# A change to a kernel

A Trainium2 kernel in Tile. Each change is traced through the code before it is run; then its result is given, and at the end why.

## The inputs

From the reference program:

~~~python
D_MODEL = 1024
BATCH = 1
SEQ = 512
DEPTH = 2
N_A_LAYERS = DEPTH // 2
N_B_LAYERS = DEPTH - N_A_LAYERS
EPS = 1e-6
NEG_INF = -1e30
GDN_QK_HEADS = 8
GDN_V_HEADS = 16
GDN_HEAD_DIM = 128
GDN_QK_DIM = GDN_QK_HEADS * GDN_HEAD_DIM
GDN_V_DIM = GDN_V_HEADS * GDN_HEAD_DIM
GDN_CONV_DIM = 2 * GDN_QK_DIM + GDN_V_DIM
GDN_IN_DIM = GDN_CONV_DIM + GDN_V_DIM + 2 * GDN_V_HEADS
GDN_CONV_WIDTH = 4
GDN_CHUNK = 64
SWA_Q_HEADS = 16
SWA_KV_HEADS = 4
SWA_GROUP = SWA_Q_HEADS // SWA_KV_HEADS
SWA_HEAD_DIM = 64
SWA_WINDOW = 128
SWA_BLOCK = 128
REL_BUCKETS = 32
REL_MAX_DISTANCE = 128
D_FF = 2816
FFN_CONV_WIDTH = 3
kernel_name = 'hybrid_gdn_swa_yoco'
_drawn_inputs = setup_inputs
def setup_inputs(seed: int = 0) -> dict:
    key = jax.random.key(seed)
    ks = jax.random.split(key, 24)
    f32 = jnp.float32
    def nrm(k, shape, scale):
        return jax.random.normal(k, shape, f32) * scale
    def gain(k, shape):
        return 1.0 + 0.02 * jax.random.normal(k, shape, f32)
    dt = jnp.exp(jax.random.uniform(ks[5], (N_A_LAYERS, GDN_V_HEADS), f32,
                                    minval=math.log(1e-3), maxval=math.log(1e-1)))
    return {
        'x': nrm(ks[0], (BATCH, SEQ, D_MODEL), 1.0),
        'a_norm_w': gain(ks[1], (N_A_LAYERS, D_MODEL)),
        'a_w_in': nrm(ks[2], (N_A_LAYERS, D_MODEL, GDN_IN_DIM), D_MODEL ** -0.5),
        'a_conv_w': nrm(ks[3], (N_A_LAYERS, GDN_CONV_WIDTH, GDN_CONV_DIM), GDN_CONV_WIDTH ** -0.5),
        'a_a_log': jnp.log(jax.random.uniform(ks[4], (N_A_LAYERS, GDN_V_HEADS), f32,
                                              minval=1.0, maxval=16.0)),
        'a_dt_bias': dt + jnp.log(-jnp.expm1(-dt)),
        'a_out_norm_w': gain(ks[6], (N_A_LAYERS, GDN_HEAD_DIM)),
        'a_w_out': nrm(ks[7], (N_A_LAYERS, GDN_V_DIM, D_MODEL), GDN_V_DIM ** -0.5),
        'kv_norm_w': gain(ks[8], (D_MODEL,)),
        'w_kv': nrm(ks[9], (D_MODEL, 2 * SWA_KV_HEADS * SWA_HEAD_DIM), D_MODEL ** -0.5),
        'b_norm_w': gain(ks[10], (N_B_LAYERS, D_MODEL)),
        'b_w_q': nrm(ks[11], (N_B_LAYERS, D_MODEL, SWA_Q_HEADS * SWA_HEAD_DIM), D_MODEL ** -0.5),
        'b_sinks': nrm(ks[12], (N_B_LAYERS, SWA_Q_HEADS), 0.5),
        'b_w_o': nrm(ks[13], (N_B_LAYERS, SWA_Q_HEADS * SWA_HEAD_DIM, D_MODEL),
                     (SWA_Q_HEADS * SWA_HEAD_DIM) ** -0.5),
        'rel_bias_table': nrm(ks[14], (REL_BUCKETS, SWA_Q_HEADS), 0.5),
        'ffn_norm_w': gain(ks[15], (DEPTH, D_MODEL)),
        'ffn_w_up': nrm(ks[16], (DEPTH, D_MODEL, 2 * D_FF), D_MODEL ** -0.5),
        'ffn_conv_w': nrm(ks[17], (DEPTH, FFN_CONV_WIDTH, 2 * D_FF), FFN_CONV_WIDTH ** -0.5),
        'ffn_conv_b': nrm(ks[18], (DEPTH, 2 * D_FF), 0.02),
        'ffn_w_down': nrm(ks[19], (DEPTH, D_FF, D_MODEL), D_FF ** -0.5),
        'final_norm_w': gain(ks[20], (D_MODEL,)),
    }
def setup_inputs(seed=0):
    import zlib
    import numpy as np
    out = dict(_drawn_inputs(seed))
    spreads = {}
    factors = {'a_out_norm_w': 4.357,
     'kv_norm_w': 8.0,
     'b_norm_w': 8.0,
     'b_sinks': 64.0,
     'ffn_norm_w': 2.879,
     'ffn_conv_b': 3.022,
     'final_norm_w': 8.722}
    for name, (base, spread) in spreads.items():
        noise = np.random.default_rng([zlib.crc32(name.encode()), seed]).standard_normal(out[name].shape)
        drawn = base * np.exp(spread * noise) if base else spread * noise
        out[name] = jnp.asarray(drawn.astype(out[name].dtype))
    for name, factor in factors.items():
        out[name] = (out[name] * factor).astype(out[name].dtype)
    return out
~~~

## The kernel

This version passes the check below. Parts that the changes do not touch are left out, as marked.

~~~python
from contextlib import ExitStack
import concourse.bass as bass
import concourse.tile as tile
from concourse import mybir
from concourse.masks import make_identity
from concourse._compat import with_exitstack
F32 = mybir.dt.float32
F32R = mybir.dt.float32r
BF16 = mybir.dt.bfloat16
AF = mybir.ActivationFunctionType
ALU = mybir.AluOpType
AX = mybir.AxisListType
PSUM = bass.MemoryType.PSUM
DRAM = bass.MemoryType.DRAM
P = 128
T = 512
NC = T // P
D = 1024
KD = D // P
EPS = 1e-6
NEG = -1e30
HQK = 8
# ... lines 23 to 28 stand in the diff
    tc: tile.TileContext,
    x,
    a_norm_w,
    a_w_in,
# ... lines 33 to 52 left out
):
    nc = tc.nc
    V, S, G, PE, SP = nc.vector, nc.scalar, nc.gpsimd, nc.tensor, nc.sync
    cp = ctx.enter_context(tc.tile_pool(name="const", bufs=1))
    dp = ctx.enter_context(tc.tile_pool(name="scratch", bufs=1, space=DRAM))
    cnt = [0]
    def nm(s):
        cnt[0] += 1
        return f"{s}_{cnt[0]}"
# ... lines 62 to 76 stand in the diff
        st = wpool.tile([P, 8, 256], F32, tag="stage", bufs=2, name=nm("stage"))
        SP.dma_start(
            st[:, :kt, :],
            w[r0 : r0 + kt * P, c0 : c0 + 256].rearrange("(k p) c -> p k c", p=P),
        )
        return st
    def cast(st, kt, half, m=P):
        hi = wpool.tile([P, 8, P], F32R, tag="whi", bufs=3, name=nm("whi"))
        lo = wpool.tile([P, 8, P], F32R, tag="wlo", bufs=3, name=nm("wlo"))
        src = st[:, :kt, half * P : half * P + m]
        S.copy(hi[:, :kt, :m], src)
        V.tensor_tensor(lo[:, :kt, :m], src, hi[:, :kt, :m].bitcast(F32), op=ALU.subtract)
        return hi, lo
# ... lines 90 to 98 stand in the diff
    def split_scaled(src, col, hi, lo):
        S.activation(hi[:], src, AF.Identity, scale=col)
# ... lines 101 to 107 stand in the diff
    make_identity(nc, ident[:])
    identr = const([P, P], F32R, s="identr")
    S.copy(identr[:], ident[:])
    ones = const([P, P], s="ones")
    V.memset(ones[:], 1.0)
    epsc = const([P, 1], s="eps")
    V.memset(epsc[:], EPS)
    onec = ones[:, 0:1]
# ... lines 116 to 122 stand in the diff
            SP.dma_start(st[r : r + k, :], ap)
            r += k
        ps = bank("g")
        PE.transpose(ps[:, :n], st[:n, :], ident[:n, :n])
        t = const([P, n], s=s)
        V.tensor_copy(t[:], ps[:, :n])
        return t
    norm_c = columns(
# ... lines 131 to 136 left out
        ],
        128,
        "normc",
    )
# ... lines 141 to 147 stand in the diff
        V.reciprocal(r[:], r[:])
        V.tensor_scalar(xs[c][:], xs[c][:], r[:, 0:1], None, op0=ALU.mult)
    xh, xl = [], []
    for k in range(KD):
# ... lines 152 to 158 stand in the diff
    win = a_w_in[0]
    QKV = 2 * HQK * P + HV * P
    gst = wpool.tile([P, 8, 256], F32, tag="stage", bufs=2, name=nm("gst"))
    G.memset(gst[:, :, 0:48], 0.0)
    c_b = QKV + HV * P
    SP.dma_start(gst[:, :, 0:16], win[:, c_b : c_b + 16].rearrange("(k p) c -> p k c", p=P))
    SP.dma_start(gst[:, :, 32:48], win[:, c_b + 16 : c_b + 32].rearrange("(k p) c -> p k c", p=P))
    gw = cast(gst, KD, 0, m=48)
    gps = bank("d")
    mm3(gps[:48, :], gw, KD, xh, xl, m=48)
    cw_c = columns([a_conv_w[0].rearrange("j (r c) -> (j r) c", c=P)], 128, "cwc")
    gp16 = const([48, 2], s="gp16")
    SP.dma_start(gp16[32:48, 0:1], a_a_log.rearrange("a h -> h a"))
    SP.dma_start(gp16[32:48, 1:2], a_dt_bias.rearrange("a h -> h a"))
# ... lines 173 to 187 stand in the diff
    for c in range(NC):
        cs = slice(c * P, (c + 1) * P)
        V.tensor_tensor_scan(R[32:48, cs], ones[32:48, 0:P], sp_r[32:48, cs], 0.0, op0=ALU.mult, op1=ALU.add)
    for c in range(NC):
        cs = slice(c * P, (c + 1) * P)
# ... lines 193 to 202 stand in the diff
    G.memset(sk[:], 0.0)
    G.affine_select(sk[:], sk[:], pattern=[[-1, 16]], compare_op=ALU.not_equal, fill=1.0, base=0, channel_multiplier=1)
# ... lines 205 to 227 stand in the diff
    beta_t, gc_t, gd_t = hc(gt[:, :, 0:16]), hc(gt[:, :, 32:48]), hc(gt[:, :, 64:80])
    ngc = const([P, 16, NC], s="ngc")
    V.tensor_scalar(ngc[:], gc_t, -1.0, None, op0=ALU.mult)
    egc = const([P, 16, NC], s="egc")
    S.activation(egc[:], gc_t, AF.Exp)
    negegc = const([P, 16, NC], s="negegc")
    V.tensor_scalar(negegc[:], egc[:], -1.0, None, op0=ALU.mult)
    egd = const([P, 16, NC], s="egd")
    S.activation(egd[:], gd_t, AF.Exp)
    gl16 = const([P, 16, NC], s="gl16")
# ... lines 238 to 251 stand in the diff
    nk = const([P, 8, NC], s="nk")
    rk2 = const([P, 8, NC], s="rk2")
    brk = const([P, 16, NC], s="brk")
    kap = const([P, 16, NC], s="kap")
# ... lines 256 to 287 stand in the diff
        V.tensor_scalar(
            sse[:, a, pr, :], pss[:, 0:8].rearrange("p (i c) -> p i c", i=2), EPS, None, op0=ALU.add
# ... lines 290 to 296 stand in the diff
        for i in range(2):
            hs = slice(4 * g + 2 * i, 4 * g + 2 * i + 2)
            V.tensor_tensor(
                brk[:, hs, :],
                beta_t[:, hs, :],
                rk2[:, 2 * g + i : 2 * g + i + 1, :].to_broadcast([P, 2, NC]),
                op=ALU.mult,
            )
            V.tensor_tensor(kap[:, hs, :], brk[:, hs, :], egd[:, hs, :], op=ALU.mult)
        nts, dts = [], []
        for i in range(2):
            kT = k2[i]
            pk = bank("g")
            for c in range(NC):
                cs = slice(c * P, (c + 1) * P)
                PE.matmul(pk[:, cs], kT[:, cs], kT[:, cs], start=True, stop=True)
            for j in range(2):
# ... lines 314 to 329 stand in the diff
                        nd[g, hh, :, b, :, :].rearrange("n s c -> s n c"),
# ... lines 331 to 387 stand in the diff
                tv,
                N[:, s, s + 1 : 32].unsqueeze(2).to_broadcast([64, n, m]),
                Tm[:, s : s + 1, 0:m].to_broadcast([64, n, m]),
                op=ALU.mult,
            )
            V.tensor_tensor(Tm[:, s + 1 : 32, 0:m], Tm[:, s + 1 : 32, 0:m], tv, op=ALU.subtract)
        SP.dma_start(td[g].rearrange("h n b s c -> (h n b) s c"), Tm[:])
        for b in range(4):
            bs = slice(32 * b, 32 * b + 32)
            SP.dma_start(
                Xg[bs, :, :].rearrange("p h (n j) -> p (h n) j", n=NC)[:, :, bs],
# ... lines 399 to 548 stand in the diff
        for j in range(2):
            V.scalar_tensor_tensor(
                fs[:, :, j, :],
                sse[:, 1, 2 * g : 2 * g + 2, :],
                P * EPS,
                fs[:, :, j, :],
                op0=ALU.mult,
                op1=ALU.add,
            )
        S.activation(f_c[:, hs, :], f_c[:, hs, :], AF.Sqrt)
        V.reciprocal(f_c[:, hs, :], f_c[:, hs, :])
    def z_group(g):
        for i in range(2):
            st = load_stage(win, 0, 8, QKV + 512 * g + 256 * i)
            for j in range(2):
                h = 4 * g + 2 * i + j
# ... lines 565 to 614 stand in the diff
        SP.dma_start(x3, x[0, :, m * P : (m + 1) * P].rearrange("(c p) e -> p c e", p=P))
# ... lines 616 to 624 stand in the diff
            m = 2 * m2 + j
            ps = bank("d")
# ... lines 627 to 638 stand in the diff
                V.tensor_tensor(acc[:], acc[:], sq[:], op=ALU.add)
        return acc
    def rstd_rows(h):
        acc = square_sum(h)
        ps = bank("g")
        PE.matmul(ps[:], ones[:], acc[:], start=True, stop=True)
        r = r2("rstd")
        S.activation(r[:], ps[:], AF.Sqrt, bias=epsc[:, 0:1], scale=1.0 / D)
        V.reciprocal(r[:], r[:])
        return r
    def normed(h, off):
# ... lines 650 to 656 stand in the diff
    def ffn(l, h, last=False):
        wup, wdn = ffn_w_up[l], ffn_w_down[l]
        uh, ul = normed(h, NFFN + 8 * l)
        rs = rstd_rows(h)
        def tap(j, t):
            i = j * 2 * NF + t
            return fcw[l][:, i : i + 1] if i < 128 else onw_c[:, 4 * l + i - 128 : 4 * l + i - 127]
        def up(w, t, tag):
# ... lines 665 to 668 left out
            acc = r2(tag)
            b = CB + 2 * NF * l + t
            S.activation(acc[:], u[:], AF.Identity, bias=norm_c[:, b : b + 1], scale=tap(2, t))
            for d in (1, 2):
                V.scalar_tensor_tensor(
                    acc[:, d:], u[:, : T - d], tap(2 - d, t), acc[:, d:], op0=ALU.mult, op1=ALU.add
                )
            return acc
        for t0, t1 in ((0, 12), (12, 22)):
            gh, gl = [], []
# ... lines 679 to 685 stand in the diff
                    b = up(cast(sv, 8, j), NF + t + j, "va")
                    V.tensor_tensor(b[:], a[:], b[:], op=ALU.mult)
                    split(b[:], gp[:, j, :], lp[:, j, :])
                    gh.append(gp[:, j, :])
                    gl.append(lp[:, j, :])
            ku = (t1 - t0) // 2
            for m2 in range(KD // 2):
                sts = [load_stage(wdn, (t0 + u * ku) * P, ku, 256 * m2) for u in range(2)]
                for j in range(2):
                    m = 2 * m2 + j
                    ps = bank("d")
# ... lines 697 to 703 stand in the diff
        wf = wpool.tile([P, D], F32, tag="whi", bufs=3, name=nm("wf"))
        SP.dma_start(wf[:], final_norm_w.rearrange("(a d) -> a d", a=1).to_broadcast([P, D]))
        acc = square_sum(h)
        ps = bank("g")
        for c in range(NC):
            PE.matmul(ps[:, c : c + 1], acc[:, c * P : (c + 1) * P], onec, start=True, stop=True)
# ... lines 710 to 712 left out
        for c in range(NC):
            for hf in range(2):
                pt = bank("d")
# ... lines 716 to 725 left out
    def bias_rows():
        SP.dma_start(sink[:], b_sinks[0:1, :].to_broadcast([P, 16]))
        V.tensor_scalar(nsink[:], sink[:], -1.0, None, op0=ALU.mult)
        oh_t = r2("u")
        SP.dma_start(oh_t[0:32, 0:P], onehot)
        SP.dma_start(oh_t[0:32, P : P + 16], rel_bias_table)
        rp = bank("d")
        PE.matmul(rp[0:16, 0:P], oh_t[0:32, P : P + 16], oh_t[0:32, 0:P], start=True, stop=True)
        rrow = r2("u")
# ... lines 735 to 746 stand in the diff
                G.memset(t[64:128, 0, :].bitcast(F32), 0.0)
        kxh, kxl = normed(h, NKV)
        rs = rstd_rows(h)
        for kv in range(2):
            st = load_stage(w_kv, 0, 8, 256 * kv)
            for i in range(2):
# ... lines 753 to 756 left out
                if kv == 0:
                    for j in range(2):
# ... lines 759 to 761 left out
                        hn_, hf_ = kbh[g][near, j, :], kbh[g][far, 1 - j, :]
                        S.copy(hn_, src)
                        S.copy(hf_, src)
                        V.tensor_tensor(kbl[g][near, j, :], src, hn_.bitcast(F32), op=ALU.subtract)
                        V.tensor_tensor(kbl[g][far, 1 - j, :], src, hn_.bitcast(F32), op=ALU.subtract)
                else:
# ... lines 768 to 779 stand in the diff
            if p % 2 == 0:
                stq[p // 2] = load_stage(b_w_q[0], 0, 8, 128 * p)
            bt = r2("u")
            b3 = bt[:].rearrange("p (j k) -> p j k", j=2)
            SP.dma_start(b3, toep[:, 2 * p : 2 * p + 2, 0:256])
            ps = bank("d")
# ... lines 786 to 788 left out
            qh, ql = r2("qh", F32R), r2("ql", F32R)
            split(qf[:], qh, ql)
            return qh, ql, b3
        def attend(p, qh, ql, b3):
            g = p // 2
            po = bank("p")
            for n in range(NC):
                ns = slice(n * P, (n + 1) * P)
                k0 = max(n - 1, 0) * P
                W = (n + 1) * P - k0
# ... lines 799 to 814 left out
                V.tensor_tensor(den, den, es, op=ALU.add)
                V.reciprocal(den, den)
                for j in range(2):
                    V.tensor_scalar(e3[:, j, :], e3[:, j, :], den[:, j : j + 1], None, op0=ALU.mult)
                pt = bank("g")
                nt = 2 * W // P
                for b in range(nt):
                    bs = slice(b * P, (b + 1) * P)
                    PE.transpose(pt[:, bs], e[:, bs], ident[:])
                pT = r2("hsq")
# ... lines 825 to 840 stand in the diff
        ah, al, at = [], [], []
        qs = [query(0), query(1)]
        for p in range(8):
            a, b = attend(p, *qs[p])
            ah.append(a)
            al.append(b)
            if p + 2 < 8:
                qs.append(query(p + 2))
        for m2 in range(KD // 2):
            st = load_stage(b_w_o[0], 0, 8, 256 * m2)
            for j in range(2):
# ... lines 852 to 861 stand in the diff
    "a_norm_w",
    "a_w_in",
    "a_conv_w",
# ... lines 865 to 884 left out
def kernel(**inputs):
# ... lines 886 to 896 left out
    for name in _INS + ["onehot"]:
        a = onehot if name == "onehot" else _np.ascontiguousarray(inputs[name])
        arrays[f"in_{name}_dram"] = a
        args.append(nc.dram_tensor(f"in_{name}_dram", a.shape, _mybir.dt.from_np(a.dtype), kind="ExternalInput").ap())
    for i, (shape, dtype) in enumerate(_OUTS):
        dt = _mybir.dt.from_np(_np.dtype(dtype))
        args.append(nc.dram_tensor(f"out_{i}_dram", shape, dt, kind="ExternalOutput").ap())
# ... lines 904 to 907 left out
~~~

## The check

Each version is built for the chip and then run in the instruction-level simulator with its race detector on. The run must end, and the outputs must be finite and agree with the reference within bounds. A version can fail by a data race, a semaphore race, a deadlock, NaN or inf, wrong values, a read of memory that it has not written, or a refusal by the build. The simulator fills memory that was never written with NaN and refuses most reads of bytes that still belong to an earlier tile. Tile gives a tile its slot at its first write; tiles of one tag take their slots in the order in which the code first writes them, while other ready work may be reordered; a deadlock over slots is found when the kernel is built.

## Change 1, to the kernel above

~~~diff
--- before.py
+++ after.py
@@ -23,6 +23,7 @@
 HV = 16
 DFF = 2816
 NF = DFF // P
+DBG = None
 @with_exitstack
 def kernel_body(
     ctx: ExitStack,
@@ -62,15 +63,31 @@
     wpool = ctx.enter_context(tc.tile_pool(name="weights", bufs=1, side="right"))
     psum = ctx.enter_context(tc.tile_pool(name="ps", bufs=1, space=PSUM))
     BANKS = {"d": 3, "g": 2, "s": 2, "p": 1}
-    scan_st, prep_st = ExitStack(), ExitStack()
-    cur = {
-        "scan": scan_st.enter_context(tc.tile_pool(name="scan", bufs=1, reuse_waits="tile")),
-        "rows": prep_st.enter_context(tc.tile_pool(name="prep", bufs=1, side="right", reuse_waits="tile")),
+    main = ctx.enter_context(tc.tile_pool(name="main", bufs=1))
+    PAIRS = {"sy": 4, "nt": 2, "kT": 2, "qT": 2, "at": 2, "ktok": 2, "vt": 2, "pz": 2, "m32": 1}
+    ROWS = {
+        "xh": 8,
+        "xl": 8,
+        "acc": 2,
+        "sz": 2,
+        "va": 2,
+        "dt": 4,
+        "ol": 1,
+        "zl": 1,
+        "rq": 2,
+        "S": 2,
+        "p6s": 1,
+        "gr": 1,
     }
-    def row(tag, bufs, dt=F32, n=T, pool="rows"):
-        return cur[pool].tile([P, n], dt, tag=tag, bufs=bufs, name=nm(tag))
+    def row(tag, dt=F32, n=T):
+        return main.tile([P, n], dt, tag=tag, bufs=ROWS[tag], name=nm(tag))
+    def pair(tag, dt=F32):
+        return main.tile([P, 2, T], dt, tag=tag, bufs=PAIRS[tag], name=nm(tag))
     def bank(tag):
         return psum.tile([P, T], F32, tag=tag, bufs=BANKS[tag], name=nm(tag))
+    def dbg(name, ap):
+        if DBG is not None and name in DBG:
+            SP.dma_start(DBG[name], ap)
     def const(shape, dt=F32, s="c"):
         return cp.tile(list(shape), dt, name=nm(s))
     def load_stage(w, r0, kt, c0):
@@ -90,9 +107,9 @@
     def mm3(ps, w, kt, xh, xl, first=True, last=True, m=P):
         hi, lo = w
         for k in range(kt):
-            PE.matmul(ps, hi[:, k, :m], xh[k][:], start=first and k == 0, stop=False)
+            PE.matmul(ps, hi[:, k, :m], xh[k], start=first and k == 0, stop=False)
             PE.matmul(ps, hi[:, k, :m], xl[k][:], start=False, stop=False)
-            PE.matmul(ps, lo[:, k, :m], xh[k][:], start=False, stop=last and k == kt - 1)
+            PE.matmul(ps, lo[:, k, :m], xh[k], start=False, stop=last and k == kt - 1)
     def split(src, hi, lo):
         S.copy(hi[:], src)
         V.tensor_tensor(lo[:], src, hi[:].bitcast(F32), op=ALU.subtract)
@@ -101,7 +118,7 @@
         V.scalar_tensor_tensor(lo[:], src, col, hi[:].bitcast(F32), op0=ALU.mult, op1=ALU.subtract)
     xs = []
     for c in range(NC):
-        xt = cur["scan"].tile([P, D], F32, tag="sy", bufs=4, name=nm("xt"))
+        xt = main.tile([P, D], F32, tag="sy", bufs=4, name=nm("xt"))
         SP.dma_start(xt[:], x[0, c * P : (c + 1) * P, :])
         xs.append(xt)
     ident = const([P, P], s="ident")
@@ -116,7 +133,7 @@
     warm = const([P, 1], s="warm")
     S.activation(warm[:], epsc[:], AF.Sqrt)
     def columns(parts, n, s):
-        st = row("acc", 2, n=P)
+        st = row("acc", n=P)
         r = 0
         for ap in parts:
             k = ap.shape[0]
@@ -141,7 +158,7 @@
     NA, NFFN, NKV, NB, CB = 0, 8, 24, 32, 40
     rx = []
     for c in range(NC):
-        junk = row("nt", 4, BF16, n=D, pool="scan")
+        junk = main.tile([P, D], F32, tag="nt", bufs=2, name=nm("junk"))
         r = const([P, 1], s="rx")
         S.activation(junk[:], xs[c], AF.Square, accum_out=r[:])
         S.activation(r[:], r[:], AF.Sqrt, bias=epsc[:, 0:1], scale=1.0 / D)
@@ -152,7 +169,7 @@
         ps = bank("g") if k % 2 else bank("s")
         for c in range(NC):
             PE.transpose(ps[:, c * P : (c + 1) * P], xs[c][:, k * P : (k + 1) * P], ident[:])
-        h, l = row("xh", 8, F32R), row("xl", 8, F32R)
+        h, l = row("xh", F32R), row("xl", F32R)
         split_scaled(ps[:], norm_c[:, NA + k : NA + k + 1], h, l)
         xh.append(h)
         xl.append(l)
@@ -173,15 +190,15 @@
     nega = const([48, 1], s="nega")
     S.activation(nega[32:48, :], gp16[32:48, 0:1], AF.Exp)
     V.tensor_scalar(nega[32:48, :], nega[32:48, :], -1.0, None, op0=ALU.mult)
-    R = row("sz", 2)
+    R = row("sz")
     G.memset(R[0:80, :], 0.0)
     dtb = gp16[32:48, 1:2]
-    sp_a = row("va", 2)
+    sp_a = row("va")
     S.activation(R[0:16, :], gps[0:16, :], AF.Sigmoid)
     S.activation(sp_a[32:48, :], gps[32:48, :], AF.Abs, bias=dtb)
     S.activation(sp_a[32:48, :], sp_a[32:48, :], AF.Exp, scale=-1.0)
     S.activation(sp_a[32:48, :], sp_a[32:48, :], AF.Ln, bias=ones[32:48, 0:1])
-    sp_r = row("va", 2)
+    sp_r = row("va")
     S.activation(sp_r[32:48, :], gps[32:48, :], AF.Relu, bias=dtb)
     V.tensor_tensor(sp_a[32:48, :], sp_a[32:48, :], sp_r[32:48, :], op=ALU.add)
     V.tensor_scalar(sp_r[32:48, :], sp_a[32:48, :], nega[32:48, 0:1], None, op0=ALU.mult)
@@ -193,10 +210,10 @@
         V.tensor_scalar(
             R[64:80, cs], R[32:48, cs], -1.0, R[32:48, c * P + P - 1 : c * P + P], op0=ALU.mult, op1=ALU.add
         )
-    gr = cur["scan"].tile([48, T], F32R, name="gr")
-    G.memset(gr[:].bitcast(F32), 0.0)
+    gr = row("gr", F32R)[0:48, :]
+    G.memset(gr.bitcast(F32), 0.0)
     S.copy(gr[0:16, :], R[32:48, :])
-    ghi2 = row("sz", 2, F32R)
+    ghi2 = row("sz", F32R)
     S.copy(ghi2[32:48, :], R[32:48, :])
     V.tensor_tensor(gr[32:48, :], R[32:48, :], ghi2[32:48, :].bitcast(F32), op=ALU.subtract)
     sk = const([48, 16], s="sk")
@@ -205,23 +222,23 @@
     G.affine_select(sk[:], sk[:], pattern=[[-1, 16]], compare_op=ALU.not_equal, fill=1.0, base=-32, channel_multiplier=1)
     skr = const([48, 16], F32R, s="skr")
     S.copy(skr[:], sk[:])
-    mneg = row("acc", 2)
+    mneg = row("acc", n=P)
     G.memset(mneg[:], 0.0)
     G.affine_select(
-        mneg[:].rearrange("p (c t) -> p c t", c=NC),
-        mneg[:].rearrange("p (c t) -> p c t", c=NC),
-        pattern=[[0, NC], [1, P]],
+        mneg[:],
+        mneg[:],
+        pattern=[[1, P]],
         compare_op=ALU.is_ge,
         fill=-(2.0**100),
         base=0,
         channel_multiplier=-1,
     )
-    mnegr = cur["scan"].tile([P, T], F32R, name="mnegr")
+    mnegr = const([P, P], F32R, s="mnegr")
     S.copy(mnegr[:], mneg[:])
     gtp = bank("g")
     for c in range(NC):
         PE.transpose(gtp[:, c * 80 : c * 80 + 80], R[0:80, c * P : (c + 1) * P], ident[0:80, 0:80])
-    gt = cur["scan"].tile([P, NC, 80], F32, name="gt")
+    gt = const([P, NC, 80], s="gt")
     S.copy(gt[:], gtp[:, 0 : NC * 80].rearrange("p (c r) -> p c r", c=NC))
     def hc(ap):
         return ap.rearrange("p c h -> p h c")
@@ -238,14 +255,12 @@
     V.tensor_tensor(gl16[:], gc_t, gd_t, op=ALU.add)
     egl = const([P, 16, NC], s="egl")
     S.activation(egl[:], gl16[:], AF.Exp)
-    def srow(tag, bufs, dt=F32, n=T):
-        return row(tag, bufs, dt, n, pool="scan")
-    Xg = cur["scan"].tile([P, 4, T], F32, name="Xg")
+    Xg = main.tile([P, 4, T], F32, tag="Xg", bufs=1, name="Xg")
     G.memset(Xg[:], 0.0)
-    m32 = cur["scan"].tile([P, T], F32, name="m32")
-    pz = cur["scan"].tile([P, T], F32, name="pz")
-    G.memset(m32[:], 0.0)
-    G.memset(pz[:], 0.0)
+    m32 = pair("m32")[:].rearrange("p h (n j) -> p (h n) j", n=NC)
+    pz = [pair("pz")[:].rearrange("p h (n j) -> p (h n) j", n=NC) for _ in range(2)]
+    for t in [m32] + pz:
+        G.memset(t, 0.0)
     sso = const([P, 16, NC], s="sso")
     f_c = const([P, 16, NC], s="fc")
     sse = const([P, 2, 8, NC], s="sse")
@@ -256,32 +271,33 @@
     nd = dp.tile([4, 4, NC, 4, 32, 32], F32, name="nd")
     td = dp.tile([4, 4, NC, 4, 32, 32], F32, name="td")
     od = dp.tile([8, P, NC, 256], F32, name="od")
+    zd = dp.tile([HV, P, T], F32, name="zd")
     yd = dp.tile([HV, P, T], F32, name="yd")
     fconv_rows = ffn_conv_w.rearrange("l j (r c) -> l (j r) c", c=P)
     onw_c = columns([fconv_rows[0, 128:132, :], fconv_rows[1, 128:132, :], a_out_norm_w], 9, "onwc")
     fcw = [columns([fconv_rows[l, 0:128, :]], 128, "fcw") for l in range(2)]
     def conv_silu(ps, t, o):
-        acc = row("acc", 2)
+        acc = row("acc")
         S.activation(acc[:], ps[:], AF.Identity, scale=cw_c[:, 96 + t : 97 + t])
         for d in range(1, 4):
             col = cw_c[:, 32 * (3 - d) + t : 32 * (3 - d) + t + 1]
             V.scalar_tensor_tensor(acc[:, d:], ps[:, : T - d], col, acc[:, d:], op0=ALU.mult, op1=ALU.add)
-        S.activation(o[:], acc[:], AF.Silu)
+        S.activation(o, acc[:], AF.Silu)
         return o
-    def proj_pair(c0, t0, alloc):
+    def proj_pair(c0, t0, out=None):
         st = load_stage(win, 0, 8, c0)
         res = []
         for i in range(2):
             w = cast(st, 8, i)
             ps = bank("d")
             mm3(ps[:], w, KD, xh, xl)
-            res.append(conv_silu(ps, t0 + i, alloc()))
+            res.append(conv_silu(ps, t0 + i, out[:, i, :] if out else row("va")[:]))
         return res
     def square_cols(lst, a, pr):
         pss = bank("g")
         for i, t in enumerate(lst):
-            sq = row("va", 2)
-            S.activation(sq[:], t[:], AF.Square)
+            sq = row("va")
+            S.activation(sq[:], t, AF.Square)
             for c in range(NC):
                 col = i * 4 + c
                 PE.matmul(pss[:, col : col + 1], sq[:, c * P : (c + 1) * P], onec, start=True, stop=True)
@@ -290,7 +306,7 @@
         )
     def prep_keys(g):
         pr = slice(2 * g, 2 * g + 2)
-        k2 = proj_pair(HQK * P + 256 * g, 8 + 2 * g, lambda: srow("kT", 4))
+        k2 = proj_pair(HQK * P + 256 * g, 8 + 2 * g, pair("kT"))
         square_cols(k2, 0, pr)
         V.reciprocal(rk2[:, pr, :], sse[:, 0, pr, :])
         S.activation(nk[:, pr, :], sse[:, 0, pr, :], AF.Sqrt)
@@ -314,16 +330,24 @@
                 hh = 2 * i + j
                 h = 4 * g + hh
                 ps = bank("g")
-                PE.matmul(ps[:], skr[:, h : h + 1].to_broadcast([48, P]), gr[:], start=True, stop=False)
-                PE.matmul(ps[:], identr[:], mnegr[:], start=False, stop=True)
-                dt = row("dt", 4)
+                PE.matmul(ps[:], skr[:, h : h + 1].to_broadcast([48, P]), gr, start=True, stop=False)
+                PE.matmul(
+                    ps[:].rearrange("p (c t) -> p c t", c=NC),
+                    identr[:],
+                    mnegr[:].unsqueeze(1).to_broadcast([P, NC, P]),
+                    start=False,
+                    stop=True,
+                )
+                dt = row("dt")
                 for c in range(NC):
                     cs = slice(c * P, (c + 1) * P)
                     S.activation(dt[:, cs], ps[:, cs], AF.Exp, bias=ngc[:, h, c : c + 1])
                 d3 = dt[:].rearrange("p (c t) -> p c t", c=NC)
                 V.tensor_tensor(d3, d3, brk[:, h, :].unsqueeze(2).to_broadcast([P, NC, P]), op=ALU.mult)
-                nt = srow("nt", 4)
-                V.tensor_tensor(nt[:], pk[:], dt[:], op=ALU.mult)
+                if j == 0:
+                    nts.append(pair("nt"))
+                nt = nts[i][:, j, :]
+                V.tensor_tensor(nt, pk[:], dt[:], op=ALU.mult)
                 for b in range(4):
                     bs = slice(32 * b, 32 * b + 32)
                     SP.dma_start(
@@ -331,57 +355,58 @@
                         nt[bs, :].rearrange("p (n c) -> p n c", n=NC)[:, :, bs],
                     )
                 dts.append(dt)
-                nts.append(nt)
         return k2, nts, dts
-    def prep_rest(g, k2, dts):
-        q2 = proj_pair(256 * g, 2 * g, lambda: srow("qT", 4))
+    def prep_queries(g):
+        q2 = proj_pair(256 * g, 2 * g, pair("qT"))
         square_cols(q2, 1, slice(2 * g, 2 * g + 2))
+        return q2
+    def prep_rest(g, k2, q2, dts):
         ktok, ats, vs = [], [], []
         for i in range(2):
             pq = bank("g")
             for c in range(NC):
                 cs = slice(c * P, (c + 1) * P)
                 PE.matmul(pq[:, cs], k2[i][:, cs], q2[i][:, cs], start=True, stop=True)
+            a2 = pair("at")
             for j in range(2):
-                at = srow("at", 5)
-                V.tensor_tensor(at[:], pq[:], dts[2 * i + j][:], op=ALU.mult)
-                ats.append(at)
+                V.tensor_tensor(a2[:, j, :], pq[:], dts[2 * i + j][:], op=ALU.mult)
+                ats.append(a2[:, j, :])
         for i in range(2):
             ps = bank("g")
             for c in range(NC):
                 cs = slice(c * P, (c + 1) * P)
                 PE.transpose(ps[:, cs], k2[i][:, cs], ident[:])
+            kt = pair("ktok")
             for j in range(2):
-                kt = srow("ktok", 5)
                 V.tensor_tensor(
-                    kt[:].rearrange("p (c t) -> p c t", c=NC),
+                    kt[:, j, :].rearrange("p (c t) -> p c t", c=NC),
                     ps[:].rearrange("p (c t) -> p c t", c=NC),
                     kap[:, 4 * g + 2 * i + j, :].unsqueeze(2).to_broadcast([P, NC, P]),
                     op=ALU.mult,
                 )
-                ktok.append(kt)
+                ktok.append(kt[:, j, :])
         for i in range(2):
-            v2 = proj_pair(2 * HQK * P + 512 * g + 256 * i, 16 + 4 * g + 2 * i, lambda: row("va", 2))
+            v2 = proj_pair(2 * HQK * P + 512 * g + 256 * i, 16 + 4 * g + 2 * i)
+            vt = pair("vt")
             for j in range(2):
                 ps = bank("g")
                 for c in range(NC):
                     cs = slice(c * P, (c + 1) * P)
                     PE.transpose(ps[:, cs], v2[j][:, cs], ident[:])
-                vt = srow("vt", 5)
                 for c in range(NC):
                     cs = slice(c * P, (c + 1) * P)
-                    S.activation(vt[:, cs], ps[:, cs], AF.Copy, scale=nk[:, 2 * g + i, c : c + 1])
-                vs.append(vt)
-        return q2, ktok, ats, vs
+                    S.activation(vt[:, j, cs], ps[:, cs], AF.Copy, scale=nk[:, 2 * g + i, c : c + 1])
+                vs.append(vt[:, j, :])
+        return ktok, ats, vs
     def solve(g, nts):
-        N = cur["scan"].tile([64, 32, 32], F32, tag="sy", bufs=4, name=nm("sN"))
-        Tm = cur["scan"].tile([64, 32, 32], F32, tag="sy", bufs=4, name=nm("sT"))
+        N = main.tile([64, 32, 32], F32, tag="sy", bufs=4, name=nm("sN"))
+        Tm = main.tile([64, 32, 32], F32, tag="sy", bufs=4, name=nm("sT"))
         SP.dma_start(N[:], nd[g].rearrange("h n b s c -> (h n b) s c"))
         tf = Tm[:].rearrange("p a b -> p (a b)")
         G.memset(tf, 0.0)
         G.memset(tf[:, 0:1024:33], 1.0)
         for s in range(31):
-            tmp = cur["scan"].tile([64, 256], F32, tag="stmp", bufs=1, name=nm("stmp"))
+            tmp = main.tile([64, 256], F32, tag="stmp", bufs=1, name=nm("stmp"))
             n, m = 31 - s, s + 1
             tv = tmp[:, : n * m].rearrange("p (a b) -> p a b", a=n)
             V.tensor_tensor(
@@ -399,150 +424,146 @@
                 td[g, :, :, b, :, :].rearrange("h n c j -> c (h n) j"),
             )
     def levels(g, nts):
-        yp = [cur["scan"].tile([P, 2, T], F32, tag="sy", bufs=4, name=nm("Y")) for _ in range(2)]
         ys = []
-        for h in range(4):
-            Y = yp[h // 2][:, h % 2, :]
-            V.transpose(Y, Xg[:, h, :])
-            y3 = Y.rearrange("p (n j) -> p n j", n=NC)
-            X3 = Xg[:, h, :].rearrange("p (n j) -> p n j", n=NC)
-            n3 = nts[h][:].rearrange("p (n j) -> p n j", n=NC)
-            m3 = m32[:].rearrange("p (n j) -> p n j", n=NC)
-            S.copy(m3[0:32, :, 32:64], n3[0:32, :, 32:64])
-            S.copy(m3[64:96, :, 96:128], n3[64:96, :, 96:128])
+        for pr in range(2):
+            Yt = pair("sy")
+            X = Xg[:, 2 * pr : 2 * pr + 2, :]
+            V.transpose(Yt[:].rearrange("p h t -> p (h t)"), X.rearrange("p h t -> p (h t)"))
+            y4 = Yt[:].rearrange("p h (n j) -> p (h n) j", n=NC)
+            x4 = X.rearrange("p h (n j) -> p (h n) j", n=NC)
+            n4 = nts[pr][:].rearrange("p h (n j) -> p (h n) j", n=NC)
+            m4, z4 = m32, pz[pr]
+            S.copy(m4[0:32, :, 32:64], n4[0:32, :, 32:64])
+            S.copy(m4[64:96, :, 96:128], n4[64:96, :, 96:128])
             pP = bank("s")
-            for c in range(NC):
+            for c in range(8):
                 PE.matmul(
                     pP[:, 64 * c : 64 * c + 64].rearrange("p (a b) -> p a b", a=2),
-                    m32[:, c * P : (c + 1) * P],
-                    X3[:, c, :].rearrange("p (a b) -> p a b", a=2)[:, :, 0:32],
+                    m4[:, c, :],
+                    x4[:, c, :].rearrange("p (a b) -> p a b", a=2)[:, :, 0:32],
                     start=True,
                     stop=True,
                 )
-            pv = pz[:].rearrange("p (a b) -> p a b", a=8)
-            S.copy(pv[:, :, 0:32], pP[:, 0:256].rearrange("p (a b) -> p a b", a=8))
+            S.copy(
+                z4.rearrange("p n (a b) -> p (n a) b", a=2)[:, :, 0:32],
+                pP[:].rearrange("p (a b) -> p a b", b=32),
+            )
             pX = bank("p")
-            for c in range(NC):
+            for c in range(8):
                 PE.matmul(
-                    pX[0:64, 32 * c : 32 * c + 32],
-                    y3[:, c, 0:64],
-                    pz[:, c * P : c * P + 32],
-                    start=True,
-                    stop=True,
+                    pX[0:64, 32 * c : 32 * c + 32], y4[:, c, 0:64], z4[:, c, 0:32], start=True, stop=True
                 )
             pY = bank("s")
-            for c in range(NC):
+            for c in range(8):
                 PE.matmul(
                     pY[:, 64 * c : 64 * c + 64].rearrange("p (a b) -> p a b", a=2),
-                    pz[:, c * P : (c + 1) * P],
-                    y3[:, c, :].rearrange("p (a b) -> p a b", a=2)[:, :, 32:64],
+                    z4[:, c, :],
+                    y4[:, c, :].rearrange("p (a b) -> p a b", a=2)[:, :, 32:64],
                     start=True,
                     stop=True,
                 )
             V.tensor_scalar(
-                X3[32:64, :, 0:32],
-                pX[32:64, 0:128].rearrange("p (n j) -> p n j", n=NC),
+                x4[32:64, :, 0:32],
+                pX[32:64, 0:256].rearrange("p (n j) -> p n j", n=8),
                 -1.0,
                 None,
                 op0=ALU.mult,
             )
-            ya = Y.rearrange("p (a b) -> p a b", a=8)[:, :, 32:64]
-            V.tensor_tensor(ya, ya, pY[:, 0:256].rearrange("p (a b) -> p a b", a=8), op=ALU.subtract)
+            ya = Yt[:].rearrange("p h (a b) -> p (h a) b", b=64)[:, :, 32:64]
+            V.tensor_tensor(ya, ya, pY[:].rearrange("p (a b) -> p a b", b=32), op=ALU.subtract)
             p6 = bank("p")
-            for c in range(NC):
+            for c in range(8):
                 PE.matmul(
-                    p6[64:128, 64 * c : 64 * c + 64], n3[0:64, c, 64:128], X3[0:64, c, 0:64], start=True, stop=True
+                    p6[64:128, 64 * c : 64 * c + 64], n4[0:64, c, 64:128], x4[0:64, c, 0:64], start=True, stop=True
                 )
-            p6s = srow("p6s", 1, n=256)
-            S.copy(p6s[64:128, :], p6[64:128, 0:256])
+            p6s = row("p6s")
+            S.copy(p6s[64:128, :], p6[64:128, :])
             p7 = bank("s")
-            for c in range(NC):
+            for c in range(8):
                 PE.matmul(
                     p7[0:64, 64 * c : 64 * c + 64],
                     p6s[64:128, 64 * c : 64 * c + 64],
-                    y3[64:128, c, 64:128],
+                    y4[64:128, c, 64:128],
                     start=True,
                     stop=True,
                 )
-            yb = y3[0:64, :, 64:128]
-            V.tensor_tensor(yb, yb, p7[0:64, 0:256].rearrange("p (n j) -> p n j", n=NC), op=ALU.subtract)
-            ys.append(Y)
+            yb = y4[0:64, :, 64:128]
+            V.tensor_tensor(yb, yb, p7[0:64, :].rearrange("p (n j) -> p n j", n=8), op=ALU.subtract)
+            ys += [Yt[:, 0, :], Yt[:, 1, :]]
         G.memset(Xg[32:64, :, :].rearrange("p h (n j) -> p (h n) j", n=NC)[:, :, 0:32], 0.0)
         return ys
     def scan(g, k2, q2, ktok, ats, vs, ys):
-        st = [None, None]
+        st = None
         for c in range(NC):
             cs = slice(c * P, (c + 1) * P)
+            sn = row("S") if c < NC - 1 else None
             for i in range(2):
                 p = 2 * g + i
                 h0 = 2 * p
-                ot = srow("o", 3, n=256)
-                rhs = []
+                si = slice(256 * i, 256 * i + 256)
+                ot = main.tile([P, 256], F32, tag="o", bufs=3, name=nm("o"))
                 if c > 0:
                     ks = bank("s")
-                    PE.matmul(ks[:, 0:256], k2[i][:, cs], st[i][:], start=True, stop=True)
-                    PE.matmul(ks[:, 256:512], q2[i][:, cs], st[i][:], start=True, stop=True)
-                    rr = srow("rr", 2, n=256)
-                    qe = srow("qe", 2, n=256)
+                    PE.matmul(ks[:, 0:256], k2[i][:, cs], st[:, si], start=True, stop=True)
+                    PE.matmul(ks[:, 256:512], q2[i][:, cs], st[:, si], start=True, stop=True)
+                    rq = row("rq")
                     for j in range(2):
-                        h = h0 + j
                         V.scalar_tensor_tensor(
-                            rr[:, j * P : (j + 1) * P],
+                            rq[:, j * P : (j + 1) * P],
                             ks[:, j * P : (j + 1) * P],
-                            negegc[:, h, c : c + 1],
+                            negegc[:, h0 + j, c : c + 1],
                             vs[2 * i + j][:, cs],
                             op0=ALU.mult,
                             op1=ALU.add,
                         )
-                        rhs.append(rr[:, j * P : (j + 1) * P])
-                    for j in range(2):
-                        h = h0 + j
+                    for j in range(2, 4):
                         S.activation(
-                            qe[:, j * P : (j + 1) * P],
-                            ks[:, 256 + j * P : 256 + (j + 1) * P],
+                            rq[:, j * P : (j + 1) * P],
+                            ks[:, j * P : (j + 1) * P],
                             AF.Copy,
-                            scale=egc[:, h, c : c + 1],
+                            scale=egc[:, h0 + j - 2, c : c + 1],
                         )
+                    rhs = [rq[:, 0:P], rq[:, P : 2 * P]]
                 else:
                     rhs = [vs[2 * i + j][:, cs] for j in range(2)]
                 pu = bank("s")
                 for j in range(2):
                     PE.matmul(pu[:, j * P : (j + 1) * P], ys[2 * i + j][:, cs], rhs[j], start=True, stop=True)
-                us = srow("us", 2, n=256)
+                us = main.tile([P, 256], F32, tag="us", bufs=2, name=nm("us"))
                 S.copy(us[:], pu[:, 0:256])
                 if c < NC - 1:
                     pS = bank("p")
                     for j in range(2):
                         js = slice(j * P, (j + 1) * P)
                         PE.matmul(pS[:, js], ktok[2 * i + j][:, cs], us[:, js], start=True, stop=True)
-                    sn = srow("S", 4, n=256)
                     if c == 0:
-                        V.tensor_copy(sn[:], pS[:, 0:256])
+                        V.tensor_copy(sn[:, si], pS[:, 0:256])
                     else:
                         for j in range(2):
+                            sj = slice(256 * i + j * P, 256 * i + (j + 1) * P)
                             V.scalar_tensor_tensor(
-                                sn[:, j * P : (j + 1) * P],
-                                st[i][:, j * P : (j + 1) * P],
+                                sn[:, sj],
+                                st[:, sj],
                                 egl[:, h0 + j, c : c + 1],
                                 pS[:, j * P : (j + 1) * P],
                                 op0=ALU.mult,
                                 op1=ALU.add,
                             )
-                    st[i] = sn
                 po = bank("s")
                 for j in range(2):
                     js = slice(j * P, (j + 1) * P)
                     PE.matmul(po[:, js], ats[2 * i + j][:, cs], us[:, js], start=True, stop=True)
                 if c > 0:
-                    V.tensor_tensor(ot[:], qe[:], po[:, 0:256], op=ALU.add)
+                    V.tensor_tensor(ot[:], rq[:, 256:512], po[:, 0:256], op=ALU.add)
                 else:
                     V.tensor_copy(ot[:], po[:, 0:256])
                 for j in range(2):
-                    jk = srow("jk", 1, n=P)
+                    jk = main.tile([P, P], F32, tag="jk", bufs=1, name=nm("jk"))
                     S.activation(
                         jk[:], ot[:, j * P : (j + 1) * P], AF.Square, accum_out=sso[:, h0 + j, c : c + 1]
                     )
                 SP.dma_start(od[p, :, c, :], ot[:])
+            st = sn
         hs = slice(4 * g, 4 * g + 4)
         fs = f_c[:, hs, :].rearrange("p (i j) c -> p i j c", i=2)
         V.tensor_scalar(f_c[:, hs, :], sso[:, hs, :], 1.0 / P, None, op0=ALU.mult)
@@ -565,50 +586,69 @@
                 w = cast(st, 8, j)
                 ps = bank("d")
                 mm3(ps[:], w, KD, xh, xl)
-                sz = row("sz", 2) if g < 3 else srow("nt", 4)
+                sz = row("sz")
                 S.activation(sz[:], ps[:], AF.Silu)
-                gated(h, sz, sz)
-                SP.dma_start(yd[h], sz[:])
-    def gated(h, sz, y):
-        ot = row("ol", 1)
-        o3 = ot[:].rearrange("p (c e) -> p c e", c=NC)
-        j = h % 2
-        SP.dma_start(o3, od[h // 2, :, :, j * P : (j + 1) * P])
-        for c in range(NC):
-            cs = slice(c * P, (c + 1) * P)
-            S.activation(ot[:, cs], ot[:, cs], AF.Copy, scale=f_c[:, h, c : c + 1])
-        pt = bank("g")
-        for c in range(NC):
-            PE.transpose(pt[:, c * P : (c + 1) * P], ot[:, c * P : (c + 1) * P], ident[:])
-        V.scalar_tensor_tensor(y[:], pt[:], onw_c[:, 8:9], sz[:], op0=ALU.mult, op1=ALU.mult)
+                SP.dma_start(zd[h], sz[:])
+    def gate_group(g):
+        for h in range(4 * g, 4 * g + 4):
+            ot, y = (row("ol"), row("zl")) if g < 3 else (row("dt"), row("va"))
+            o3 = ot[:].rearrange("p (c e) -> p c e", c=NC)
+            j = h % 2
+            SP.dma_start(o3, od[h // 2, :, :, j * P : (j + 1) * P])
+            SP.dma_start(y[:], zd[h])
+            for c in range(NC):
+                cs = slice(c * P, (c + 1) * P)
+                S.activation(ot[:, cs], ot[:, cs], AF.Copy, scale=f_c[:, h, c : c + 1])
+            pt = bank("g")
+            for c in range(NC):
+                PE.transpose(pt[:, c * P : (c + 1) * P], ot[:, c * P : (c + 1) * P], ident[:])
+            V.scalar_tensor_tensor(y[:], pt[:], onw_c[:, 8:9], y[:], op0=ALU.mult, op1=ALU.mult)
+            SP.dma_start(yd[h], y[:])
     for g in range(4):
         k2, nts, dts = prep_keys(g)
         solve(g, nts)
-        q2, ktok, ats, vs = prep_rest(g, k2, dts)
+        q2 = prep_queries(g)
+        if g > 0:
+            z_group(g - 1)
+        ktok, ats, vs = prep_rest(g, k2, q2, dts)
         ys = levels(g, nts)
-        if g > 1:
-            z_group(g - 2)
+        if g > 0:
+            gate_group(g - 1)
         scan(g, k2, q2, ktok, ats, vs, ys)
-    z_group(2)
     z_group(3)
-    prep_st.close()
-    scan_st.close()
-    cur["rows"] = ctx.enter_context(tc.tile_pool(name="rows", bufs=1, reuse_waits="tile"))
-    ROWS = {"xh": 8, "xl": 8, "hsq": 3, "rstd": 1, "u": 3, "ga": 4, "va": 2, "qh": 2, "ql": 2, "h": 8}
-    def r2(tag, dt=F32):
-        return row(tag, ROWS[tag], dt)
-    def pair(tag):
-        return cur["rows"].tile([P, 2, T], F32R, tag=tag, bufs=8, name=nm(tag))
+    gate_group(3)
+    ROLES = {
+        "xh": ["xh"],
+        "xl": ["xl"],
+        "hsq": ["acc", "acc", "ol"],
+        "u": ["sz", "sz", "zl"],
+        "ga": ["dt"],
+        "va": ["va"],
+        "rstd": ["p6s"],
+        "qh": ["rq"],
+        "ql": ["S"],
+    }
+    YROLE = ["kT", "qT", "nt", "nt", "sy", "sy", "kT", "qT", "sy", "sy", "at", "at", "ktok", "ktok", "vt", "vt"]
+    turn = {}
+    def nxt(role, tags):
+        turn[role] = turn.get(role, -1) + 1
+        return tags[turn[role] % len(tags)]
+    def r2(role, dt=F32):
+        return row(nxt(role, ROLES[role]), dt)
+    def wide(role):
+        return pair(nxt("wide", YROLE), F32R)
     yh, yl = [], []
     for h2 in range(HV // 2):
-        a, b = pair("G"), pair("L")
+        a, b = wide("G"), wide("L")
         for j in range(2):
             yr = r2("u")
             SP.dma_start(yr[:], yd[2 * h2 + j])
             split(yr[:], a[:, j, :], b[:, j, :])
             yh.append(a[:, j, :])
             yl.append(b[:, j, :])
-    hT = []
+    h4 = main.tile([P, 4, T], F32, tag="Xg", bufs=1, name="h4")
+    h22 = [pair("pz") for _ in range(2)]
+    hT = [h4[:, m, :] for m in range(4)] + [h22[m // 2][:, m % 2, :] for m in range(4)]
     for m in range(KD):
         xr = r2("hsq")
         x3 = xr[:].rearrange("p (c e) -> p c e", c=NC)
@@ -616,9 +656,7 @@
         pt = bank("g")
         for c in range(NC):
             PE.transpose(pt[:, c * P : (c + 1) * P], x3[:, c, :], ident[:])
-        t = r2("h")
-        S.copy(t[:], pt[:])
-        hT.append(t)
+        S.copy(hT[m], pt[:])
     for m2 in range(KD // 2):
         sts = [load_stage(a_w_out[0], 1024 * u, 8, 256 * m2) for u in range(2)]
         for j in range(2):
@@ -627,12 +665,13 @@
             for u in range(2):
                 w = cast(sts[u], 8, j)
                 mm3(ps[:], w, 8, yh[8 * u : 8 * u + 8], yl[8 * u : 8 * u + 8], first=u == 0, last=u == 1)
-            V.tensor_tensor(hT[m][:], hT[m][:], ps[:], op=ALU.add)
+            V.tensor_tensor(hT[m], hT[m], ps[:], op=ALU.add)
+    dbg("h1", hT[0])
     def square_sum(h):
         acc = None
         for k in range(KD):
             sq = r2("hsq")
-            S.activation(sq[:], h[k][:], AF.Square)
+            S.activation(sq[:], h[k], AF.Square)
             if acc is None:
                 acc = sq
             else:
@@ -650,7 +689,7 @@
         xh, xl = [], []
         for k in range(KD):
             a, b = r2("xh", F32R), r2("xl", F32R)
-            split_scaled(h[k][:], norm_c[:, off + k : off + k + 1], a, b)
+            split_scaled(h[k], norm_c[:, off + k : off + k + 1], a, b)
             xh.append(a)
             xl.append(b)
         return xh, xl
@@ -679,7 +718,7 @@
             for t in range(t0, t1, 2):
                 sg = load_stage(wup, 0, 8, t * P)
                 sv = load_stage(wup, 0, 8, DFF + t * P)
-                gp, lp = pair("G"), pair("L")
+                gp, lp = wide("G"), wide("L")
                 for j in range(2):
                     a = up(cast(sg, 8, j), t + j, "ga")
                     S.activation(a[:], a[:], AF.Silu)
@@ -697,7 +736,7 @@
                     for u in range(2):
                         us = slice(u * ku, u * ku + ku)
                         mm3(ps[:], cast(sts[u], ku, j), ku, gh[us], gl[us], first=u == 0, last=u == 1)
-                    V.tensor_tensor(h[m][:], h[m][:], ps[:], op=ALU.add)
+                    V.tensor_tensor(h[m], h[m], ps[:], op=ALU.add)
         if last:
             final(h)
     def final(h):
@@ -735,12 +774,11 @@
         V.memset(rrow[0:16, :], NEG)
         V.tensor_copy(rrow[0:16, 1 : P + 1], rp[0:16, 0:P])
         SP.dma_start(rb[:], rrow[0:16, :].unsqueeze(1).to_broadcast([16, P, T]))
-    Vp = cur["rows"].tile([P, NC, 576], F32, name="Vp")
-    G.memset(Vp[:], 0.0)
+    Vp = main.tile([P, NC, 256], F32, tag="m32", bufs=1, name="Vp")
     def attention(h):
         toep = rb[:].rearrange("h r w -> h (r w)")[:, 0 : P * (T - 1)].rearrange("h (q w) -> q h w", w=T - 1)
-        kbh = [pair("G") for g in range(4)]
-        kbl = [pair("L") for g in range(4)]
+        kbh = [wide("G") for g in range(4)]
+        kbl = [wide("L") for g in range(4)]
         for a, b in zip(kbh, kbl):
             for t in (a, b):
                 G.memset(t[0:64, 1, :].bitcast(F32), 0.0)
@@ -768,12 +806,7 @@
                     pt = bank("g")
                     for c in range(NC):
                         PE.transpose(pt[:, c * P : (c + 1) * P], f[:, c * P : (c + 1) * P], ident[:])
-                    for j in range(2):
-                        c0 = 64 + P * (2 * i + j)
-                        S.copy(
-                            Vp[:, :, c0 : c0 + 64],
-                            pt[:].rearrange("p (c e) -> p c e", c=NC)[:, :, 64 * j : 64 * j + 64],
-                        )
+                    S.copy(Vp[:, :, i * P : (i + 1) * P], pt[:].rearrange("p (c e) -> p c e", c=NC))
         qxh, qxl = normed(h, NB)
         stq = {}
         def query(p):
@@ -825,16 +858,15 @@
                 S.copy(pT[:, 0 : 2 * W], pt[:, 0 : 2 * W])
                 for b in range(nt):
                     j, kb = b // (nt // 2), b % (nt // 2)
-                    c0 = P * g + (64 if j == 0 else 0)
                     PE.matmul(
-                        po[:, ns],
-                        Vp[:, k0 // P + kb, c0 : c0 + P],
+                        po[64 * j : 64 * j + 64, ns],
+                        Vp[:, k0 // P + kb, 64 * g : 64 * g + 64],
                         pT[:, b * P : (b + 1) * P],
-                        start=b == 0,
-                        stop=b == nt - 1,
+                        start=kb == 0,
+                        stop=kb == nt // 2 - 1,
                     )
             if p % 2 == 0:
-                at[:] = [pair("G"), pair("L")]
+                at[:] = [wide("G"), wide("L")]
             a, b = at[0][:, p % 2, :], at[1][:, p % 2, :]
             split(po[:], a, b)
             return a, b
@@ -852,10 +884,12 @@
                 m = 2 * m2 + j
                 ps = bank("d")
                 mm3(ps[:], cast(st, 8, j), KD, ah, al)
-                V.tensor_tensor(h[m][:], h[m][:], ps[:], op=ALU.add)
+                V.tensor_tensor(h[m], h[m], ps[:], op=ALU.add)
     bias_rows()
     ffn(0, hT)
+    dbg("h2", hT[0])
     attention(hT)
+    dbg("h3", hT[0])
     ffn(1, hT, last=True)
 _INS = [
     "x",
~~~

### Trace

1. The diff, hunk by hunk.
   - `DBG = None` and `dbg` are added.
   - One pool `main` replaces `scan`, `prep` and `rows`. It gets tables `PAIRS` and `ROWS`, and the helpers `row`, `pair`.
   - `mm3` passes `xh[k]` without `[:]`.
   - `junk` becomes F32 in tag `nt`; `gr` becomes a row tile; `mneg` and `mnegr` shrink to 128 columns; `gt` moves to const.
   - `m32` and the two `pz` become [P,8,128] views.
   - `kT`, `qT`, `nt`, `at`, `ktok` and `vt` become pair tiles.
   - `levels` works on two heads at once, with full-bank `pP`, `pY`, `p6`, `p7`.
   - `scan` keeps both states in one `S` row, and `rq` joins `rr` and `qe`.
   - `z_group` stores to `zd`, and `gate_group` reads it.
   - The late phases map roles to old tags through `ROLES`, `YROLE` and `nxt`.
   - `hT` lives in tags `Xg` and `pz`; `Vp` takes tag `m32` with 256 columns.
   - The attention output is written per 64-partition half.

2. Does it fit? In bytes per partition:
   - Pairs: 16384 (`sy`) + 7 x 8192 + 4096 (`m32`) = 77824.
   - Rows: 34 tiles of 2048 = 69632.
   - Others: `Xg` 8192, `o` 3072, `us` 2048, `jk` 512, `stmp` 1024. `main` is 162304.
   - Weights: 16384 + 12288 + 12288 = 40960.
   - Visible const: six 512-byte tiles (`ident`, `identr`, `ones`, `normc`, `cwc`, `mnegr`) 3072, `gt` 1280, `fcw` 1024, ten [P,16,NC] 2560, `sse`, `nk` and `rk2` 512, small ones about 600. That is about 9050.
   - The sum is about 212300. The Trainium skill's SBUF page gives 224 KiB less a 16 KiB scratch, or 212992. The visible sum fits narrowly. Attention temporaries in lines 799 to 814 are left out and cannot be counted.

3. Operand forms. `xh[k]` is a tile in the first projections and an AP in the FFN down projection. The unchanged line `S.activation(junk[:], xs[c], AF.Square` already passes a tile directly as an operand. `mm3` leans on the same acceptance for `matmul`; nothing printed contradicts it. `gr` is an AP, and `gr.bitcast(F32)` is the same call on an AP as `hi[:].bitcast(F32)`.

4. Mask matmul. The output is `ps` as [P,4,128] and the moving operand is `mnegr` with a step of 0 over 4. That is 512 columns in one bank, same partitions, `start=False`. Every chunk gets the same triangle, as before.

5. `levels`, pr=0.
   - `V.transpose` works on [128,1024], in independent 32x32 blocks, so doubling the width leaves each block's result alone.
   - `pP` takes c = 0..7 at 64*c, ending at 512. The copy reads 16 groups of 32 and writes 16 of `(n a)`; the counts match.
   - `pX` fills 256 columns and is read as n=8. `ya` is [P,16,32] against `pY` 16x32.
   - `p6` rows 64:128 fill 512 columns, and `p6s[64:128, :]` is written before `p7` reads exactly those rows.
   - Do the columns of `z4` outside the written 0:32 and 64:96 hold NaN? `for t in [m32] + pz: G.memset(t, 0.0)` zeroes them, and nothing else writes there.

6. `scan` with `S` at two slots. At c=0 `sn` takes slot 0. At c=1 `sn` takes slot 1 and `st` is slot 0. At c=2 `sn` needs slot 0, whose readers all stand in iteration c=1. At c=3 `sn` is None and slot 1 is read. `rq[:, 256:512]` is written for j=2,3 with `egc[:, h0 + j - 2]`, the right heads. Bank `s` serves `ks`, `pu`, `po`: `po` can take the bank of `ks`, whose readers come before `pu`. No cycle arises.

7. `zd`. `z_group(g-1)` writes it before `gate_group(g-1)` reads it, and `f_c` for group g-1 comes from `scan(g-1)`, one trip earlier. The last trips `z_group(3)`, `gate_group(3)` follow `scan(3)`. `y` is loaded, multiplied in place and stored, and the single `zl` slot frees with that store.

8. Persistent tiles. `h4` needs `Xg`, last touched by the memset that ends `levels(3)`. `h22` needs both `pz` tiles and `Vp` needs `m32`; both are finished in `levels(3)`. These open without difficulty.

9. The role map for `hsq`. Before, `hsq` had three interchangeable slots. Now it is `["acc", "acc", "ol"]`, with `acc` at 2 slots and `ol` at 1, picked by `turn[role] % 3`. Can a long-lived `hsq` tile land on `ol`? `square_sum` has one: `acc` is the k=0 tile, held through seven adds and then read by `PE.matmul(ps[:], ones[:], acc[:], ...)`. With `acc` in tag `acc` the other `acc` slot and `ol` serve the rest. With it in `ol`, the third draw after it asks for `ol` again.

10. The phase at the first `square_sum`. `nxt` starts at index 0. The `hT` loop calls `xr = r2("hsq")` for m = 0..7, using indices 0..7. The `yh` loop draws role `u` only, and the output projection draws none. `bias_rows()` draws `u` in its printed lines and no `hsq`. In `ffn(0, hT)`, `normed` draws `xh` and `xl`. Then `rstd_rows` calls `square_sum`:
    - k=0: index 8, 8 % 3 = 2, tag `ol`. This tile becomes `acc`.
    - k=1: index 9, tag `acc`. k=2: index 10, tag `acc`.
    - k=3: index 11, 11 % 3 = 2, tag `ol`.

11. Following k=3. `S.activation(sq[:], h[3], AF.Square)` is the first write of a second `ol` tile. `ROWS["ol"]` is 1, so it needs the k=0 tile released. That release waits for every accessor of `acc`, including `V.tensor_tensor(acc[:], acc[:], sq[:])` at k=3 and the closing matmul. The k=3 add reads the very tile that cannot get a slot. Reordering does not help, since the edge is a true data dependency. The earlier user of `ol`, `gate_group(2)`, is long released and plays no part. Does a hidden line shift the count? Everything between the `hT` loop and this call is printed, except the tail of `bias_rows`, whose rows are visibly `u`. The cycle therefore closes.

12. Remaining places, briefly. `po[64 * j : 64 * j + 64, ns]` with `start=kb == 0`: the halves lie in different quadrants, and the PSUM page makes groups in different quadrants of a bank independent. `Vp` columns `64 * g` match the copy `i * P : (i + 1) * P`, since head 2i+j sits at 128i+64j. `dbg` emits nothing while `DBG` is None.

13. Weighing. The arithmetic of the pair rewrite holds in the lines traced. The `hsq` rotation places the held accumulator in a one-slot tag and asks for that tag again three draws later, on every schedule. Slot cycles are found at build, so this is expected before any value is computed. The narrow space total is the lesser doubt. The forecast is a deadlock over the `ol` slot in the first `square_sum`.

Verdict before the run: it deadlocks (chance of passing: 4 in 100).

### Result

The version deadlocked.

~~~text
DeadlockException: Deadlock detected!
Tile ol_1092_5328 (needed by I-5329, InstActivation from kernel.py::674) is waiting for a slot of tag 'ol' of pool 'main' (bufs=1); all of that tag's slots are held by ol_1089_5320.
Tile acc_1096_5340 (needed by I-5341, InstActivation from kernel.py::674) is waiting for a slot of tag 'acc' of pool 'main' (bufs=2); all of that tag's slots are held by acc_1093_5331, acc_1094_5334.
Tile d_1120_5468 (needed by I-5469, InstMatmult from kernel.py::110) is waiting for a slot of tag 'd' of pool 'ps' (bufs=3); all of that tag's slots are held by d_1105_5358, d_1110_5394, d_1115_5432.
Tile stage_1147_5656 (needed by I-5657, InstDMACopy from kernel.py::95) is waiting for a slot of tag 'stage' of pool 'weights' (bufs=2); all of that tag's slots are held by stage_1123_5502, stage_1124_5504.
Tile whi_1137_5582 (needed by I-5584, InstTensorCopy from kernel.py::104) is waiting for a slot of tag 'whi' of pool 'weights' (bufs=3); all of that tag's slots are held by whi_1118_5464, whi_1127_5508, whi_1132_5544.
If the tiles on a line above must be live at the same time, raise bufs= for their tag or give some of them another tag.
  line 938, in kernel: with _tile.TileContext(nc) as tc:
~~~

## Trying a fix

Steps 10 and 11 found it: `ol_1089_5320` is the held k=0 accumulator, `ol_1092_5328` the k=3 square; the other waits follow. The accumulator needs a slot outside the rotation: `p6s`, free until `rstd` is written. No other printed draw shows this slip.

~~~diff
--- before.py
+++ after.py
@@ -671,5 +671,5 @@
         acc = None
         for k in range(KD):
-            sq = r2("hsq")
+            sq = r2("hsq" if k else "rstd")
             S.activation(sq[:], h[k], AF.Square)
             if acc is None:
~~~

The seven squares drawn from `hsq` each free at their add, so no held tile meets the rotation. `p6s` has one slot: `rstd` can take it after the matmul that reads `acc`, and the previous `rstd` ends before the next sum's inputs exist. No space is added. The risk is a fault the deadlock hid: role draws in the left-out attention or `final` lines, or wrong values in rewritten code. A pass is likely. Chance of passing: 80 in 100.

The patched version passed the check.

The patched version passed, though it was not run on a chip. The run confirms that `"hsq" if k else "rstd"` breaks the cycle, and the check found no fault behind it. The patch cures the fault. It adds no ordering in the printed lines, since `rstd` already follows the matmul that reads `acc`, and it gives up no part of the change; the other seven squares keep the rotation. The lines that read `rstd` are left out, so the printed code does not show that the previous `rstd` ends before the next sum's inputs exist; the pass shows only that no deadlock arises there.

## Why change 1 failed

A tile that holds a one-slot tag deadlocks with the next tile of that tag when any use of the first depends on the second. The rule applies here by `"ol": 1`, the fixed pick `turn[role] % len(tags)` and the message. Before the change `hsq` was one tag with three interchangeable slots, so k=3 could take the slot that k=1 had freed.

On a chip. The build stops while the instructions are being ordered, so no program exists and nothing reaches a chip.

The trace in hindsight. The forecast was right and by the real cause. Steps 9 to 11 decided it with indices 8 to 11 modulo 3; the message names the same pair.

Step 6 is false: "At c=3 `sn` is None and slot 1 is read". By its own numbering c=2 wrote slot 0, so c=3 reads slot 0.

Step 10's "The `yh` loop draws role `u` only" is false: it also draws `wide`, whose turns do not move the `hsq` index.

Step 11 is false twice. "The earlier user of `ol`, `gate_group(2)`": the `xr` draws at indices 2 and 5 also took `ol`, later. "is printed, except the tail of `bias_rows`": that tail stands in the diff, while the lines that define `rb` and `sink`, which also run in between, are left out; the message settles the count.

Step 2's sums recount correctly. The space doubt rested partly on left-out attention lines; the patched version, with the same tables, settles it. The deadlock result does not itself test the values in steps 3 to 8; the patched version passes with those lines.

To carry over. When a change splits one multi-slot tag into a rotation over several tags, find each tile held across later draws, count the rotation index at which it is drawn, and check that its tag is not asked for again, beyond its slots, by a tile on which a use of the held tile depends.
